# A change to a kernel

A Trainium2 kernel in raw Bass. Each change is traced through the code before it is run; then its result is given, and at the end why.

## The inputs

From the reference program:

~~~python
D_MODEL = 1024
BATCH = 1
SEQ = 512
DEPTH = 2
N_MIXERS = 2
N_NSA_LAYERS = (DEPTH + 1) // 2
N_FOX_LAYERS = DEPTH // 2
HEAD_DIM = 64
N_HEADS = D_MODEL // HEAD_DIM
HQ = N_HEADS * HEAD_DIM
NSA_GROUPS = 4
NSA_REP = N_HEADS // NSA_GROUPS
NSA_KV = NSA_GROUPS * HEAD_DIM
CMP_LEN = 32
CMP_STRIDE = 16
SEL_LEN = 64
N_SEL = 16
WINDOW = 512
PHI_HIDDEN = 256
Q_CHUNK = 64
N_BRANCH = 3
NSA_PROJ = HQ + 6 * NSA_KV + N_BRANCH * N_HEADS
FORCE_SCORE = 1e4
FOX_BLOCK = 128
FOX_PROJ = 3 * HQ + N_HEADS
D_FF = 2816
CONV_WIDTH = 3
ROPE_THETA = 10000.0
ALPHA = (2 * DEPTH) ** 0.25
BETA = (8 * DEPTH) ** -0.25
LN_EPS = 1e-5
kernel_name = "nsa_fox_interleaved_deepnorm_convffn"
_drawn_inputs = setup_inputs
def setup_inputs(seed: int = 0) -> dict:
    key = jax.random.key(seed)
    ks = jax.random.split(key, 24)
    nrm = jax.random.normal
    f32 = jnp.float32
    NA, NF = N_NSA_LAYERS, N_FOX_LAYERS
    return {
        "x": nrm(ks[0], (BATCH, SEQ, D_MODEL), f32),
        "nsa_w_in": nrm(ks[1], (NA, D_MODEL, NSA_PROJ), f32) * D_MODEL ** -0.5,
        "nsa_b_gate": nrm(ks[2], (NA, N_BRANCH * N_HEADS), f32) * 0.1,
        "nsa_pe": nrm(ks[3], (NA, CMP_LEN, HEAD_DIM), f32) * 0.1,
        "nsa_phik_w1": nrm(ks[4], (NA, CMP_LEN * HEAD_DIM, PHI_HIDDEN), f32) * (CMP_LEN * HEAD_DIM) ** -0.5,
        "nsa_phik_b1": nrm(ks[5], (NA, PHI_HIDDEN), f32) * 0.02,
        "nsa_phik_w2": nrm(ks[6], (NA, PHI_HIDDEN, HEAD_DIM), f32) * PHI_HIDDEN ** -0.5,
        "nsa_phiv_w1": nrm(ks[7], (NA, CMP_LEN * HEAD_DIM, PHI_HIDDEN), f32) * (CMP_LEN * HEAD_DIM) ** -0.5,
        "nsa_phiv_b1": nrm(ks[8], (NA, PHI_HIDDEN), f32) * 0.02,
        "nsa_phiv_w2": nrm(ks[9], (NA, PHI_HIDDEN, HEAD_DIM), f32) * PHI_HIDDEN ** -0.5,
        "nsa_w_o": nrm(ks[10], (NA, HQ, D_MODEL), f32) * HQ ** -0.5 * BETA,
        "fox_w_in": nrm(ks[11], (NF, D_MODEL, FOX_PROJ), f32) * D_MODEL ** -0.5,
        "fox_b_f": jax.random.uniform(ks[12], (NF, N_HEADS), f32, 1.0, 5.0),
        "fox_w_o": nrm(ks[13], (NF, HQ, D_MODEL), f32) * HQ ** -0.5 * BETA,
        "ffn_w_up": nrm(ks[14], (DEPTH, D_MODEL, 2 * D_FF), f32) * D_MODEL ** -0.5,
        "ffn_conv_w": nrm(ks[15], (DEPTH, CONV_WIDTH, 2 * D_FF), f32) * CONV_WIDTH ** -0.5,
        "ffn_conv_b": nrm(ks[16], (DEPTH, 2 * D_FF), f32) * 0.02,
        "ffn_w_down": nrm(ks[17], (DEPTH, D_FF, D_MODEL), f32) * D_FF ** -0.5 * BETA,
        "ln1_g": 1.0 + nrm(ks[18], (DEPTH, D_MODEL), f32) * 0.02,
        "ln1_b": nrm(ks[19], (DEPTH, D_MODEL), f32) * 0.02,
        "ln2_g": 1.0 + nrm(ks[20], (DEPTH, D_MODEL), f32) * 0.02,
        "ln2_b": nrm(ks[21], (DEPTH, D_MODEL), f32) * 0.02,
    }
def setup_inputs(seed=0):
    import zlib
    import numpy as np
    out = dict(_drawn_inputs(seed))
    spreads = {}
    factors = {'nsa_b_gate': 8.0,
     'nsa_pe': 5.609,
     'nsa_phik_w1': 2.995,
     'nsa_phik_b1': 58.251,
     'nsa_phik_w2': 2.926,
     'nsa_phiv_b1': 8.0,
     'ffn_conv_b': 6.115}
    for name, (base, spread) in spreads.items():
        noise = np.random.default_rng([zlib.crc32(name.encode()), seed]).standard_normal(out[name].shape)
        drawn = base * np.exp(spread * noise) if base else spread * noise
        out[name] = __import__('jax').numpy.asarray(drawn.astype(out[name].dtype))
    for name, factor in factors.items():
        out[name] = (out[name] * factor).astype(out[name].dtype)
    return out
~~~

## The kernel

This version passes the check below. Parts that the changes do not touch are left out, as marked.

~~~python
from contextlib import ExitStack
import concourse.bass as bass
from concourse import mybir
F32 = mybir.dt.float32
F32R = mybir.dt.float32r
BF16 = mybir.dt.bfloat16
ALU = mybir.AluOpType
ACT = mybir.ActivationFunctionType
AX = mybir.AxisListType
P = 128
D, SEQ, DEPTH = 1024, 512, 2
HD = 64
HEADS = D // HD
GROUPS, REP = 4, 4
KV = GROUPS * HD
CMP_LEN, CMP_STRIDE, PHI = 32, 16, 256
NCMP = (SEQ - CMP_LEN) // CMP_STRIDE + 1
NG = 3 * HEADS
FF = 2816
FB = FF // P
KB = D // P
QT = SEQ // P
LP = CMP_LEN // 2
ALPHA = (2 * DEPTH) ** 0.25
EPS = 1e-5
SCALE = HD ** -0.5
NEG = -1e30
FLOOR = -1e28
R = 3
C_NSA = 0
C_WO0 = C_NSA + 4 + 4 * GROUPS
C_UP0 = C_WO0 + KB
C_DN0 = C_UP0 + 2 * FB
C_FOX = C_DN0 + 3 * KB
C_WO1 = C_FOX + 3 * KB
C_UP1 = C_WO1 + KB
C_DN1 = C_UP1 + 2 * FB
C_END = C_DN1 + 3 * KB
DN_BLOCKS = (8, 8, FB - 16)
# ... lines 40 to 46 stand in the diff
def build_trunk(nc, t, out):
    with ExitStack() as ctx:
        def sb(name, shape, dt=F32):
            return ctx.enter_context(nc.sbuf_tensor(name, shape, dt))
        def sem(name):
            return ctx.enter_context(nc.semaphore(name))
        xh = sb("xh", [P, KB, SEQ], F32R)
        xl = sb("xl", [P, KB, SEQ], F32R)
        raw = sb("raw", [P, R, KB, P])
        wh = sb("wh", [P, R, KB, P], F32R)
        wl = sb("wl", [P, R, KB, P], F32R)
        work = sb("work", [P, 5 * SEQ])
# ... lines 59 to 62 left out
        onesd = sb("onesd", [P, P])
# ... lines 64 to 71 left out
        eps = sb("eps", [P, 1])
# ... lines 73 to 85 left out
        ps = ctx.enter_context(nc.psum_tensor("ps", [P, 8, 512], F32))
# ... lines 87 to 105 left out
        prologue, nsa, fox, (onat,), (gh, gl) = overlay(
# ... lines 107 to 115 left out
            [("gh", [P, FB, SEQ], F32R), ("gl", [P, FB, SEQ], F32R)])
        w1k, w1v, _, kc2, kp, wg_raw, wg_h, wg_l = prologue
        oh, ol = nsa[0:2]
        qh, ql, ka, kb, vh, vl, qf = ([nsa[2 + n], nsa[9 + n]] for n in range(7))
        cosT, sinT = nsa[16:18]
        oh2, ol2 = fox[0:2]
        fqh, fql, fkh, fkl, fvh, fvl, biasq, biask = ([fox[2 + n], fox[10 + n]] for n in range(8))
        wf_raw, wf_h, wf_l, fz, fe, fone, fcum = fox[18:25]
        xnat = z[:, :, :].rearrange("p (m a) s -> p m (a s)", m=QT)
        tmpf, rot1, rot2 = (work[:, n * SEQ:(n + 1) * SEQ] for n in range(3))
# ... lines 126 to 135 stand in the diff
        s_wu = sem("w_used")
        s_ld = [sem(f"loaded{n}") for n in range(12)]
        s_cst = sem("consts_ready")
# ... lines 139 to 160 left out
        s_pl = sem("proj_lo")
# ... lines 162 to 172 left out
        s_ol = sem("o_lo")
# ... lines 174 to 184 left out
        s_ct = sem("cmp_probs_turned")
        s_cc = sem("cmp_probs_copied")
        s_fw = sem("forget_w_split")
# ... lines 188 to 193 stand in the diff
        s_c1 = sem("conv_tap1")
        s_c2 = sem("conv_tap0")
        s_gelu = sem("gelu")
# ... lines 197 to 211 stand in the diff
        s_y = sem("affine_dve")
        s_ya = sem("affine_act")
# ... lines 214 to 219 left out
        def _(sp):
# ... lines 221 to 228 left out
            def load(c, slot, src, nk=KB):
                if not isinstance(c, int) or c >= R:
                    sp.wait_ge(s_wl, c - (R - 1))
                sp.dma_start(raw[:, slot, 0:nk, :], src).then_inc(s_raw[slot], 16)
            def cols(w, a):
                return w[:, bass.ds(a, P)].rearrange("(k p) c -> p k c", p=P)
# ... lines 235 to 277 left out
            def load_ffn(l, c_up, c_dn):
# ... lines 279 to 286 left out
                with sp.Fori(0, KB) as i:
                    for r in range(3):
                        nk = DN_BLOCKS[r]
                        src = dn[r * 8 * P:(r * 8 + nk) * P, bass.ds(i * P, P)].rearrange("(k p) c -> p k c", p=P)
                        load(c_dn + 3 * i + r, (c_dn + r) % R, src, nk)
            load_out(C_WO0, t["nsa_w_o"][0])
            load_ffn(0, C_UP0, C_DN0)
            w_fox = t["fox_w_in"][0]
            for r in range(3):
                load(C_FOX + r, (C_FOX + r) % R, cols(w_fox, r * D))
# ... lines 297 to 303 stand in the diff
                if used is not None:
                    sp.wait_ge(s_sc, used)
                sp.dma_start(biasq[par][2:4, :, :].bitcast(F32), t["cum"][0:2, bass.ds(2 * pair, 2), :]).then_inc(s_bl[par], 16)
# ... lines 307 to 314 stand in the diff
                    for r in range(3):
                        load(C_FOX + 3 * pair + r, (C_FOX + r) % R, cols(w_fox, pair * P + r * D))
                    load_rows(pair, par, NSA_UNITS + 8 * (2 * i + par + 1))
            load_out(C_WO1, t["fox_w_o"][0])
            load_ffn(1, C_UP1, C_DN1)
# ... lines 320 to 326 left out
        def _(pool):
# ... lines 328 to 341 left out
            def rope_pool(g, k):
# ... lines 343 to 347 left out
                if n:
                    pool.wait_ge(s_pl, n)
                nc.gpsimd.tensor_tensor(rot1, tmpf if k == 0 else qf[par][:, k - 2, :], cosT[:, :], ALU.mult).then_inc(s_r1, 1)
                pool.wait_ge(s_r1, rn + 1)
                pool.wait_ge(s_r2, rn + 1)
                nc.gpsimd.tensor_tensor(rot1, rot1, rot2, ALU.add).then_inc(s_r3, 1)
                pool.wait_ge(s_ph, n + 1)
                pool.wait_ge(s_r3, rn + 1)
# ... lines 356 to 365 stand in the diff
                    pool.wait_ge(s_y, 8 * n + k + 1)
                    nc.gpsimd.tensor_tensor(xl[:, k, :], z[:, k, :], xh[:, k, :].bitcast(F32), ALU.subtract).then_inc(s_xp, 1)
            for c in range(7):
                lo(c, c % R)
            for n in range(NSA_ITEMS):
# ... lines 371 to 373 left out
            los(NSA_ITEMS + 7, C_UP0 + 3 - (NSA_ITEMS + 7))
            ln_pool(0, False)
            los(C_UP0 + 3, C_DN0 - (C_UP0 + 3))
# ... lines 377 to 382 stand in the diff
            los_down(C_DN1)
            ln_pool(3, True)
        @block.scalar
        def _(act):
# ... lines 387 to 390 left out
            def landed(c):
                return sum(2 if 4 <= x < C_WO0 and (x - 4) % 4 < 2 else 1 for x in range(c + 1) if x % R == c % R)
# ... lines 393 to 397 left out
            def hi_at(base, k, i=0, step=0, nk=KB):
                c = base + k
                n = c // R + 1 + RAW_EXTRA[c % R]
                hi(c + step * i if step else c, c % R, nk, n + (step // R) * i if step else n)
# ... lines 402 to 505 left out
            for g in range(GROUPS):
                for v in range(32):
                    u, w = 32 * g + v, v % 8
                    item = (g, 3) if v < 8 else (g + 1, v // 8 - 1)
                    turned = v < 8 or g < GROUPS - 1
                    for x in ([0, 1, 2] if u == 0 else [v + 2]):
# ... lines 512 to 520 stand in the diff
                        swap_keys(item[0])
# ... lines 522 to 527 stand in the diff
                        item_hi(*item)
                    if g < GROUPS - 1 and w == 4:
# ... lines 530 to 553 stand in the diff
                    act.wait_ge(s_nrm, 8 * n + k + 1)
                    scale, bias = vecs[:, g0 + k:g0 + k + 1], vecs[:, g0 + 16 + k:g0 + 17 + k]
                    if final:
# ... lines 557 to 563 stand in the diff
                    if step:
                        hi_at(ca, 2, i, step)
                    act.wait_ge(s_wu, c + 1)
                    if not isinstance(j, int) or jj > 0:
                        act.wait_ge(s_g, jj)
                    bk = (ca - c_up) % 6
                    nc.scalar.activation(ua, ps[:, bk, :], ACT.Identity, scale=conv[:, l, 2, bass.ds(j, 1)],
                                         bias=conv[:, l, 3, bass.ds(j, 1)]).then_inc(s_c0, 1)
                    act.wait_ge(s_c2, 2 * jj + 1)
                    nc.scalar.activation(ga, ua, ACT.Gelu_apprx_tanh).then_inc(s_gelu, 1)
                    hi_at(ca, 3, i, step)
                    act.wait_ge(s_wu, c + 2)
                    nc.scalar.activation(ub, ps[:, bk + 1, :], ACT.Identity, scale=conv[:, l, 2, bass.ds(FB + j, 1)],
                                         bias=conv[:, l, 3, bass.ds(FB + j, 1)]).then_inc(s_c0, 1)
                    act.wait_ge(s_g, jj + 1)
                    nc.scalar.activation(gh[:, bass.ds(j, 1), :].rearrange("p a s -> p (a s)"), gf, ACT.Copy).then_inc(s_gh, 1)
                pair(0, c_up)
# ... lines 581 to 609 stand in the diff
            def fox_value_copy(c, n_lo, bank=BP):
                act.wait_ge(s_wu, c + 1)
                act.wait_ge(s_pl, n_lo)
                nc.scalar.activation(tmpf, ps[:, bank, :], ACT.Copy).then_inc(s_pf, 1)
            fox_value_copy(C_FOX + 2, NSA_ITEMS, BT + 1)
            act.wait_ge(s_px, NSA_ITEMS + 1)
            nc.scalar.activation(fvh[0][:, :, :], ps[:, BX, :].rearrange("p (m c) -> p m c", m=QT), ACT.Copy).then_inc(s_ph, 1)
            def fox_value_hi(par, nv, used):
                act.wait_ge(s_px, nv)
                act.wait_ge(s_pv, used)
                nc.scalar.activation(fvh[par][:, :, :], ps[:, BX, :].rearrange("p (m c) -> p m c", m=QT), ACT.Copy).then_inc(s_ph, 1)
            def fox_stages(pair, p0, i, step, first=False, more=True):
                par = p0 % 2
                U = NSA_UNITS + 8 * pair
                for v in range(8):
# ... lines 625 to 635 left out
                    if more and v in (1, 4):
# ... lines 637 to 639 left out
                        nc.scalar.activation(fqh[1 - par][:, :] if r == 0 else fkh[1 - par][:, :], ps[:, (BP, BX)[r], :], ACT.Copy,
                                             scale=SCALE if r == 0 else 1.0).then_inc(s_ph, 1)
                    if more and v in (0, 2, 5):
                        hi_at(C_FOX, 3 * (p0 + 1) + (0, 2, 5).index(v) + 2, i, 3 * step)
# ... lines 644 to 646 left out
            fox_stages(0, 0, 0, 0, first=True)
            with act.Fori(0, 3) as i:
                for r in range(2):
# ... lines 650 to 658 stand in the diff
                    act.wait_ge(s_yt, 4 * half + m + 1)
                    nc.scalar.activation(onat[:, m, half * 512:(half + 1) * 512], ps[:, 2 * m + half, :], ACT.Copy).then_inc(s_yc, 1)
        @block.tensor
        def _(pe):
            def mm3(o, ah, al, bh, bl, start, stop):
                nc.tensor.matmul(o, ah, bh, start=start, stop=False)
                nc.tensor.matmul(o, ah, bl, start=False, stop=False)
                return nc.tensor.matmul(o, al, bh, start=False, stop=stop)
            pe.wait_ge(s_ld[0], 16)
            for k in range(KB):
                for m in range(QT):
                    if k == 0:
                        pe.wait_ge(s_xn[m], 16)
                    last = nc.tensor.transpose(ps[:, k, m * P:(m + 1) * P], xnat[:, m, k * P:(k + 1) * P], ident[:, :])
                last.then_inc(s_xt, 1)
            def chunk(c, slot, bank, srch, srcl, k0=0, nk=KB, first=True, final=True):
                pe.wait_ge(s_wl, c + 1)
                for k in range(nk):
                    last = mm3(ps[:, bank, :], wh[:, slot, k, :], wl[:, slot, k, :], srch[:, k0 + k, :], srcl[:, k0 + k, :],
                               first and k == 0, final and k == nk - 1)
                last.then_inc(s_wu, 1)
            def kstep(c, slot, k, bank=BP):
                if k == 0:
                    pe.wait_ge(s_wl, c + 1)
                last = mm3(ps[:, bank, :], wh[:, slot, k, :], wl[:, slot, k, :], xh[:, k, :], xl[:, k, :], k == 0, k == KB - 1)
                if k == KB - 1:
                    last.then_inc(s_wu, 1)
# ... lines 686 to 797 left out
            def cmp_turn(H):
                pe.wait_ge(s_cp, H + 1)
                for i in range(QT):
                    last = nc.tensor.transpose(ps[0:NCMP, BX, i * P:(i + 1) * P], csm[:, i, :], ident[:, :])
                last.then_inc(s_ct, 1)
# ... lines 803 to 809 left out
            def pv(u, loc, bank, v_h, v_l, start, stop):
# ... lines 811 to 813 left out
                for kt in range(i + 1):
                    last = mm3(o, v_h[:, kt, :], v_l[:, kt, :], pth[:, b, kt * P:(kt + 1) * P], ptl[:, b, kt * P:(kt + 1) * P],
                               start and kt == 0, stop and kt == i)
                last.then_inc(s_pv, 1)
            def nsa_pv(u):
                g, v = u // 32, u % 32
                h, i, br = v // 8, v % 8 // 2, v % 2
                H = 4 * g + h
                bank = BO + H % 2
                if v % 8 == 0:
                    if H >= 2:
                        pe.wait_ge(s_ol, H - 1)
                    pe.wait_ge(s_cc, H + 1)
                if br == 0:
# ... lines 828 to 834 stand in the diff
            pe.wait_ge(s_vc, 4)
            pe.wait_ge(s_ge, 4)
            nsa_scores(0)
            nsa_scores(1)
# ... lines 839 to 846 stand in the diff
                        nsa_scores(u + 2)
                    if g < GROUPS - 1:
                        n = 4 * (g + 1) + v // 8
                        if v % 8 == 0:
# ... lines 851 to 881 stand in the diff
                    for r in range(2):
                        slot = (c_up + r) % R
                        last = mm3(ps[:, r, :], wh[:, slot, k, :], wl[:, slot, k, :], xh[:, k, :], xl[:, k, :], k == 0, k == KB - 1)
                last.then_inc(s_wu, 2)
                with pe.Fori(0, (FB - 1) // 3) as i:
                    for r in range(3):
# ... lines 888 to 905 stand in the diff
                last = mm3(ps[0:HEADS, BT, :], wf_h[:, k, :], wf_l[:, k, :], xh[:, k, :], xl[:, k, :], k == 0, k == KB - 1)
                if k == KB - 1:
                    last.then_inc(s_fp, 1)
                kstep(C_FOX, C_FOX % R, k)
                kstep(C_FOX + 1, (C_FOX + 1) % R, k, BX)
            def value_turn(n):
                pe.wait_ge(s_pf, n)
                for m in range(QT):
                    last = nc.tensor.transpose(ps[:, BX, m * P:(m + 1) * P], tmpf[:, m * P:(m + 1) * P], ident[:, :])
                last.then_inc(s_px, 1)
# ... lines 916 to 930 left out
            def fox_pv(u, v, par, pair):
                h, i = v // 4, v % 4
                if i == 0:
                    pe.wait_ge(s_ol, HEADS + 2 * pair + h - 1)
                if v == 0:
                    pe.wait_ge(s_pl, NSA_ITEMS + 3 * pair + 3)
                cs = slice(h * HD, (h + 1) * HD)
                pv(u, (v, i), BO + h, fvh[par][:, :, cs], fvl[par][:, :, cs], True, True)
            def fox_stages(pair, par, rows_next, first=False, more=True):
                U = NSA_UNITS + 8 * pair
                for v in range(8):
                    if v + 2 < 8:
                        fox_scores(U + v + 2, v + 2, par, pair, None)
                    elif more:
# ... lines 945 to 950 stand in the diff
                            if k == 0 and not r:
                                pe.wait_ge(s_pf, NSA_ITEMS + pair + 1)
                            kstep(C_FOX + 3 * (pair + 1) + r, (C_FOX + r) % R, k, (BP, BX, BP)[r])
                    turn(U + v, (v, v % 4))
                    if v == 0 and not first:
                        pe.wait_ge(s_pl, NSA_ITEMS + 3 * pair)
                        value_turn(NSA_ITEMS + pair + 1)
                    if v:
# ... lines 959 to 964 stand in the diff
            with pe.Fori(0, 3) as i:
                for r in range(2):
# ... lines 967 to 976 stand in the diff
                else:
                    pe.wait_ge(s_ya, k + 1 - k // 3)
                for m in range(QT):
                    last = nc.tensor.transpose(ps[:, 2 * m + k // 4, k % 4 * P:(k % 4 + 1) * P], z[:, k, m * P:(m + 1) * P], ident[:, :])
                    if k % 4 == 3:
# ... lines 982 to 988 stand in the diff
                dve.wait_ge(s_xh, k + 1)
                nc.vector.tensor_tensor(xl[:, k, :], ps[:, k, :], xh[:, k, :].bitcast(F32), ALU.subtract).then_inc(s_x, 1)
            dve.wait_ge(s_gw, 1)
            nc.vector.tensor_tensor(wg_l[:, :, :], wg_raw[:, :, :], wg_h[:, :, :].bitcast(F32), ALU.subtract).then_inc(s_gw, 1)
            def cmp_blocks(src):
                dve.wait_ge(s_vc, 2)
                if src:
                    dve.wait_ge(s_hid, 1)
                for g in range(GROUPS):
                    if g % 2 == 0:
                        dve.wait_ge(s_kc, 2 * src + g // 2 + 1)
# ... lines 1000 to 1099 left out
            for g in range(GROUPS):
                for v in range(32):
                    u, w = 32 * g + v, v % 8
                    H = u // 8
# ... lines 1104 to 1123 left out
                    if w == 7 and following:
                        cmp_scale(H + 1)
# ... lines 1126 to 1173 stand in the diff
                            affine(k - 1)
                        continue
# ... lines 1176 to 1178 left out
                    if k - 2 in XL_DVE:
                        dve.wait_ge(s_y, 8 * n + k - 1)
                        nc.vector.tensor_tensor(xl[:, k - 2, :], z[:, k - 2, :], xh[:, k - 2, :].bitcast(F32), ALU.subtract).then_inc(s_x, 1)
            def ffn_dve(l, c_up, c_dn, n):
# ... lines 1183 to 1189 left out
                def pair(j, bank):
                    jj = FB * l + j
                    taps(ua, j, j, bank, 2 * jj)
                    taps(ub, j, FB + j, bank + 1, 2 * jj + 1)
                    dve.wait_ge(s_gelu, jj + 1)
                    dve.wait_ge(s_c2, 2 * jj + 2)
                    nc.vector.tensor_tensor(gf, ga, ub, ALU.mult).then_inc(s_g, 1)
                    dve.wait_ge(s_gh, jj + 1)
                    sel = lambda a: a[:, bass.ds(j, 1), :].rearrange("p a s -> p (a s)")
                    nc.vector.tensor_tensor(sel(gl), gf, sel(gh).bitcast(F32), ALU.subtract).then_inc(s_gl, 1)
                pair(0, 0)
# ... lines 1201 to 1211 stand in the diff
            ln_dve(1, False)
            def fox_lo(par, r, n):
                dve.wait_ge(s_ph, n + 1)
                if r == 0:
                    nc.vector.scalar_tensor_tensor(out=fql[par][:, :], in0=ps[:, BP, :], scalar=SCALE, in1=fqh[par][:, :].bitcast(F32),
                                                   op0=ALU.mult, op1=ALU.subtract).then_inc(s_pl, 1)
                elif r == 1:
                    nc.vector.tensor_tensor(fkl[par][:, :], ps[:, BX, :], fkh[par][:, :].bitcast(F32), ALU.subtract).then_inc(s_pl, 1)
                else:
                    nc.vector.tensor_tensor(fvl[par][:, :, :], ps[:, BX, :].rearrange("p (m c) -> p m c", m=QT), fvh[par][:, :, :].bitcast(F32),
                                            ALU.subtract).then_inc(s_pl, 1)
            hs = slice(0, HEADS)
            dve.wait_ge(s_fp, 1)
            nc.vector.tensor_scalar(fz[hs, :], ps[hs, BT, :], bf[:, 0:1], None, ALU.add).then_inc(s_fd, 1)
            dve.wait_ge(s_fa, 2)
# ... lines 1227 to 1242 stand in the diff
            unit_max(NSA_UNITS + 1, (1, 1))
            unit_scale(NSA_UNITS, (0, 0), False)
            def fox_stages(pair, par, first=False, more=True):
# ... lines 1246 to 1312 left out
~~~

## The check

Each version is built for the chip and then run in the instruction-level simulator with its race detector on. The run must end, and the outputs must be finite and agree with the reference within bounds. A version can fail by a data race, a semaphore race, a deadlock, NaN or inf, wrong values, a read of memory that it has not written, or a refusal by the build. The simulator fills memory that was never written with NaN and refuses most reads of bytes that still belong to an earlier tile. The race detector takes semaphore waits and drains, with what follows from them, as order. Queue order serves between TensorE's matmuls and transposes, except in the row-tile case below; on another engine it does not order a compute instruction's write after an earlier compute instruction's read, whatever the distance. It also counts as data races, when nothing orders them, two engines on one PSUM bank and 32-partition quadrant, reads included; two matmuls from different row tiles of one tiling mode into one bank and quadrant; and two Pool instructions in which different Q7 cores both read or both write the same 16 partitions, the cores being counted from each operand's start partition. A wait on an engine's compute instruction covers its earlier compute instructions. Most reads of SBUF or PSUM bytes last written under another tensor's name are refused, padding included.

## Change 1, to the kernel above

~~~diff
--- before.py
+++ after.py
@@ -40,7 +40,7 @@
 NSA_UNITS = HEADS * QT * 2
 FOX_UNITS = HEADS * QT
 NSA_ITEMS = 4 * GROUPS
-Z0 = 8
+NSHIFT = 5
 FOX_STEPS = [(0, 4), (4, 8), (8, 11), (11, 14), (14, 16), (16, 18), (18, 21), (21, 24)]
 XL_DVE = (4, 7)
 XL_POOL = tuple(k for k in range(KB) if k not in XL_DVE)
@@ -126,10 +126,12 @@
         pct = work[:, 3 * SEQ:5 * SEQ].rearrange("p (a s) -> p a s", a=2)
         ua, ub, ga, gf = (work[:, n * SEQ:(n + 1) * SEQ] for n in range(4))
         zsum = work[:, 4 * SEQ:5 * SEQ]
-        sq = work[:, 0:4 * SEQ].rearrange("p (a s) -> p a s", a=4)
-        std = zsum
-        rstd = work[:, 1 * SEQ:2 * SEQ]
+        sq = work[:, 0:2 * SEQ].rearrange("p (a s) -> p a s", a=2)
+        sqsum, shift = (work[:, n * SEQ:(n + 1) * SEQ] for n in (2, 3))
+        rstd, std, var, delta = work[:, 0:SEQ], sqsum, shift, zsum
         BP, BX, BS, BT, BO = 0, 1, 2, 4, 6
+        B_SHIFT, B_DELTA, B_SQ = 3, 4, 5
+        B_DOWN = 6
         s_raw = [sem(f"raw_landed{n}") for n in range(R)]
         s_wh = sem("w_hi")
         s_wl = sem("w_lo")
@@ -188,6 +190,7 @@
         s_fp = sem("forget_products")
         s_fa = sem("forget_act_steps")
         s_fd = sem("forget_dve_steps")
+        s_fm = sem("forget_ones")
         s_cd = sem("cum_stored")
         s_bl = [sem(f"cum_rows{p}") for p in range(2)]
         s_c0 = sem("conv_tap2")
@@ -197,15 +200,23 @@
         s_g = sem("gated")
         s_gh = sem("gated_hi")
         s_gl = sem("gated_lo")
-        s_zs0 = sem("zsum_cleared")
-        s_z1 = sem("z_first")
-        s_z2 = sem("z_second")
+        s_za = sem("z_from_lo")
+        s_zb = sem("z_from_x")
+        s_z1 = sem("z_whole")
         s_zs = sem("z_summed")
-        s_mean = sem("mean")
-        s_cent = sem("centred")
+        s_m1 = sem("shift_product")
+        s_shift = sem("shift")
+        s_cent = sem("shifted")
         s_sq = sem("squared")
-        s_sp = sem("squares_paired")
-        s_var = sem("variance")
+        s_acc = sem("squares_summed")
+        s_pa = sem("squares_product")
+        s_m2 = sem("delta_products")
+        s_e = sem("mean_square")
+        s_dl = sem("delta_copied")
+        s_d2 = sem("delta_squared")
+        s_vr = sem("variance")
+        s_sub = sem("centred_dve")
+        s_subp = sem("centred_pool")
         s_std = sem("std")
         s_rstd = sem("rstd")
         s_nrm = sem("normed")
@@ -297,7 +308,10 @@
             sp.wait_ge(s_wu, C_FOX)
             sp.dma_start(wf_raw[:, :, :], w_fox[:, 3 * D:3 * D + HEADS].rearrange("(k p) c -> p k c", p=P)).then_inc(s_ld[6], 16)
             sp.dma_start(bf[:, :], t["fox_b_f"].rearrange("a h -> h a")).then_inc(s_ld[6], 16)
-            sp.wait_ge(s_fd, 12)
+            for r in range(3):
+                load(C_FOX + 3 + r, (C_FOX + r) % R, cols(w_fox, P + r * D))
+            sp.wait_ge(s_fd, 7)
+            sp.wait_ge(s_fm, 5)
             sp.dma_start(t["cum"].rearrange("r h s -> h r s"), cstack[0:HEADS, :, :].bitcast(F32)).then_inc(s_cd, 16)
             sp.wait_ge(s_cd, 16)
             def load_rows(pair, par, used):
@@ -307,8 +321,6 @@
                 sp.dma_start(biask[par][0:2, :, :].bitcast(F32), t["cum"][2:4, bass.ds(2 * pair, 2), :]).then_inc(s_bl[par], 16)
             load_rows(0, 0, None)
             load_rows(1, 1, None)
-            for r in range(3):
-                load(C_FOX + 3 + r, (C_FOX + r) % R, cols(w_fox, P + r * D))
             with sp.Fori(0, 3) as i:
                 for par in range(2):
                     pair = 2 * i + par + 2
@@ -356,10 +368,11 @@
                 dh, dl = (ka[par][:, 0, :], ka[par][:, 1, :]) if k == 0 else (qh[par][:, k - 2, :], ql[par][:, k - 2, :])
                 nc.gpsimd.tensor_tensor(dl, rot1, dh.bitcast(F32), ALU.subtract).then_inc(s_pl, 1)
             def ln_pool(n, final):
-                for m in range(KB // 2):
-                    pool.wait_ge(s_sq, 8 * n + 2 * m + 2)
-                    a = 2 * (m % 2)
-                    nc.gpsimd.tensor_tensor(sq[:, a, :], sq[:, a, :], sq[:, a + 1, :], ALU.add).then_inc(s_sp, 1)
+                pool.wait_ge(s_dl, n + 1)
+                for k in range(NSHIFT, KB):
+                    pool.wait_ge(s_cent, 8 * n + k + 1)
+                    pool.wait_ge(s_sq, 8 * n + k + 1)
+                    nc.gpsimd.tensor_tensor(z[:, k, :], z[:, k, :], delta, ALU.subtract).then_inc(s_subp, 1)
                 if final:
                     return
                 for k in XL_POOL:
@@ -377,6 +390,8 @@
             los_down(C_DN0)
             los(C_FOX, 3)
             ln_pool(1, False)
+            for ones in (fone[:, :], *(b[par][0:4, :, :].bitcast(F32) for par in range(2) for b in (biasq, biask))):
+                nc.gpsimd.memset(ones, 1.0).then_inc(s_fm, 1)
             los(C_FOX + 3, C_UP1 + 3 - (C_FOX + 3))
             ln_pool(2, False)
             los(C_UP1 + 3, C_DN1 - (C_UP1 + 3))
@@ -512,9 +527,6 @@
                         uu = 32 * g + x
                         if uu < NSA_UNITS:
                             unit_exp(uu, (uu, uu % 8 // 2))
-                    if w == 0:
-                        act.wait_ge(s_ct, u // 8 + 1)
-                        nc.scalar.activation(pct[0:NCMP, u // 8 % 2, :], ps[0:NCMP, BX, :], ACT.Copy).then_inc(s_cc, 1)
                     if w == 6 and u + 2 < NSA_UNITS:
                         cmp_exp(u // 8 + 1)
                     if w == 5 and turned and item[1] == 0:
@@ -522,6 +534,9 @@
                     if g < GROUPS - 1 and w == 7:
                         item_copy(g + 1, v // 8)
                     unit_hi(u, (u, w // 2))
+                    if w == 0:
+                        act.wait_ge(s_ct, u // 8 + 1)
+                        nc.scalar.activation(pct[0:NCMP, u // 8 % 2, :], ps[0:NCMP, BX, :], ACT.Copy).then_inc(s_cc, 1)
                     if w == 1 and u > 8:
                         head_hi(u - 1, (u // 8 - 1) % 2, (u // 8 - 1) % 2, (u // 8 - 1) // 2)
                     if turned and w == (2 if item[1] == 1 else 3):
@@ -530,24 +545,38 @@
                         c = 4 + 4 * (g + 1) + v // 8
                         hi(c + 2, (c + 2) % R)
             head_hi(NSA_UNITS, 1, 1, KB - 1)
-            def out_act(c0):
+            def shift_act(n):
+                act.wait_ge(s_m1, n + 1)
+                nc.scalar.activation(shift, ps[:, B_SHIFT, :], ACT.Copy, scale=KB / NSHIFT).then_inc(s_shift, 1)
+            def square(n, k):
+                act.wait_ge(s_cent, 8 * n + k + 1)
+                if k >= 2:
+                    act.wait_ge(s_acc, 6 * n + max(k - 2, 1))
+                nc.scalar.activation(sq[:, k % 2, :], z[:, k, :], ACT.Square).then_inc(s_sq, 1)
+            def out_act(c0, n):
                 with act.Fori(0, 2) as i:
                     for r in range(3):
                         hi_at(c0, r + 2, i, 3)
-                for j in range(6, KB + 1):
-                    hi_at(c0, j + 2)
+                shift_act(n)
+                for k in range(4):
+                    square(n, k)
+                hi_at(c0, 8)
+                square(n, 4)
+                square(n, 5)
+                hi_at(c0, 9)
+                square(n, 6)
+                hi_at(c0, 10)
+                square(n, 7)
             def ln_act(n, final):
                 g0 = (n // 2) * 8 + (0 if n % 2 == 0 else 32)
-                for k in range(KB):
-                    act.wait_ge(s_cent, 8 * n + k + 1)
-                    if k >= 4:
-                        act.wait_ge(s_var, 4 * n + k // 2 - 1)
-                    nc.scalar.activation(sq[:, k % 4, :], z[:, k, :], ACT.Square).then_inc(s_sq, 1)
+                act.wait_ge(s_m2, 3 * n + 3)
+                nc.scalar.activation(delta, ps[:, B_DELTA, :], ACT.Copy).then_inc(s_dl, 1)
+                nc.scalar.activation(var, ps[:, B_DELTA, :], ACT.Square).then_inc(s_d2, 1)
+                act.wait_ge(s_vr, n + 1)
+                nc.scalar.activation(std, var, ACT.Sqrt, bias=eps[:, 0:1]).then_inc(s_std, 1)
                 if n == 1:
                     act.wait_ge(s_ld[6], 64)
                     nc.scalar.activation(wf_h[:, :, :], wf_raw[:, :, :], ACT.Copy).then_inc(s_fw, 1)
-                act.wait_ge(s_var, 4 * n + KB // 2)
-                nc.scalar.activation(std, ps[:, 7, :], ACT.Sqrt, bias=eps[:, 0:1]).then_inc(s_std, 1)
                 for k in range(KB):
                     if final and k in (3, 6):
                         continue
@@ -557,7 +586,7 @@
                         nc.scalar.activation(z[:, k, :], z[:, k, :], ACT.Identity, scale=scale, bias=bias).then_inc(s_ya, 1)
                     else:
                         nc.scalar.activation(xh[:, k, :], z[:, k, :], ACT.Identity, scale=scale, bias=bias).then_inc(s_xh, 1)
-            def ffn_act(l, c_up, c_dn):
+            def ffn_act(l, c_up, c_dn, n):
                 def pair(j, ca, i=0, step=0):
                     c = ca + step * i
                     jj = FB * l + j
@@ -581,29 +610,47 @@
                 with act.Fori(0, (FB - 1) // 3) as i:
                     for r in range(3):
                         pair(1 + 3 * i + r, c_up + 2 + 2 * r, i, 6)
-                with act.Fori(0, KB - 1) as i:
+                def dn_hi(j, r, i=0, step=0):
+                    if j < KB - 1 or r == 0:
+                        hi_at(c_dn + 3 * j, r + 2, i, step, DN_BLOCKS[(r + 2) % 3])
+                    elif l == 0:
+                        hi_at(c_dn + 3 * KB, r - 1)
+                with act.Fori(0, KB - 3) as i:
                     for r in range(3):
-                        hi_at(c_dn, r + 2, i, 3, DN_BLOCKS[(r + 2) % 3])
-                hi_at(c_dn + 3 * (KB - 1), 2, nk=DN_BLOCKS[2])
+                        dn_hi(0, r, i, 3)
+                dn_hi(5, 0)
+                shift_act(n)
+                for k in range(4):
+                    square(n, k)
+                dn_hi(5, 1)
+                square(n, 4)
+                dn_hi(5, 2)
+                dn_hi(6, 0)
+                square(n, 5)
+                dn_hi(6, 1)
+                dn_hi(6, 2)
+                dn_hi(7, 0)
+                square(n, 6)
+                dn_hi(7, 1)
+                dn_hi(7, 2)
                 if l == 0:
-                    hi_at(c_dn + 3 * KB, 0)
-                    hi_at(c_dn + 3 * KB, 1)
                     hi_at(c_dn + 3 * KB, 2)
-            out_act(C_WO0)
+                square(n, 7)
+            out_act(C_WO0, 0)
             ln_act(0, False)
-            ffn_act(0, C_UP0, C_DN0)
+            ffn_act(0, C_UP0, C_DN0, 1)
             ln_act(1, False)
-            act.wait_ge(s_fd, 6)
+            act.wait_ge(s_fd, 1)
             nc.scalar.activation(fe[0:HEADS, :], fz[0:HEADS, :], ACT.Abs).then_inc(s_fa, 1)
             act.wait_ge(s_fa, 1)
             nc.scalar.activation(fe[0:HEADS, :], fe[0:HEADS, :], ACT.Exp, scale=-1.0).then_inc(s_fa, 1)
             act.wait_ge(s_wu, C_FOX + 1)
             nc.scalar.activation(fqh[0][:, :], ps[:, BP, :], ACT.Copy, scale=SCALE).then_inc(s_ph, 1)
-            act.wait_ge(s_fd, 7)
+            act.wait_ge(s_fd, 2)
             nc.scalar.activation(fe[0:HEADS, :], fe[0:HEADS, :], ACT.Ln).then_inc(s_fa, 1)
             act.wait_ge(s_wu, C_FOX + 2)
             nc.scalar.activation(fkh[0][:, :], ps[:, BX, :], ACT.Copy).then_inc(s_ph, 1)
-            act.wait_ge(s_fd, 9)
+            act.wait_ge(s_fd, 4)
             nc.scalar.activation(cstack[0:HEADS, 0, :], fcum[0:HEADS, :], ACT.Copy).then_inc(s_fa, 1)
             hi_at(C_FOX, 3)
             hi_at(C_FOX, 4)
@@ -650,9 +697,9 @@
                     fox_stages(1 + r + 2 * i, 1 + r, i, 2)
             fox_stages(7, 7, 0, 0, more=False)
             head_hi(NSA_UNITS + FOX_UNITS, 1, 1, KB - 1, oh2)
-            out_act(C_WO1)
+            out_act(C_WO1, 2)
             ln_act(2, False)
-            ffn_act(1, C_UP1, C_DN1)
+            ffn_act(1, C_UP1, C_DN1, 3)
             ln_act(3, True)
             for half in range(2):
                 for m in range(0, QT, 2):
@@ -828,7 +875,7 @@
                     nc.tensor.matmul(ps[0:HD, bank, i * P:(i + 1) * P], vcd[:, g, :], pct[0:NCMP, H % 2, i * P:(i + 1) * P], start=True, stop=False)
                 cs = slice(br * HD, (br + 1) * HD)
                 pv(u, (u, i), bank, vh[g % 2][:, :, cs], vl[g % 2][:, :, cs], False, br == 1)
-            pe.wait_ge(s_cst, 2)
+            pe.wait_ge(s_cst, 3)
             pe.wait_ge(s_cmpr, 2)
             cmp_scores(0)
             item_steps(3)
@@ -839,8 +886,6 @@
             for g in range(GROUPS):
                 for v in range(32):
                     u = 32 * g + v
-                    if v % 8 == 0:
-                        cmp_turn(u // 8)
                     if v % 8 == 4 and u + 4 < NSA_UNITS:
                         cmp_scores(u // 8 + 1)
                     if u + 2 < NSA_UNITS:
@@ -851,31 +896,50 @@
                             pe.wait_ge(s_pf, n)
                         kstep(4 + n, (4 + n) % R, v % 8)
                     turn(u, (u, v % 8 // 2))
+                    if v % 8 == 0:
+                        cmp_turn(u // 8)
                     if u:
                         nsa_pv(u - 1)
                     if v % 8 == 1 and (g < GROUPS - 1 or v == 1):
                         pe.wait_ge(s_cc, u // 8 + 1)
                         item_turn(*((g + 1, v // 8 - 1) if v > 1 else (g, 3)))
             nsa_pv(NSA_UNITS - 1)
-            def out_pe(c0, heads, zb, oh, ol):
-                pe.wait_ge(s_ol, heads)
-                def one(j, ca, i, step):
-                    bank = (ca - c0) % 3
-                    pe.wait_ge(s_z1, zb + j - 2)
-                    chunk(ca + step * i if step else ca, ca % R, bank, oh, ol)
-                with pe.Fori(0, 2) as i:
-                    for r in range(3):
-                        one(3 * i + r, c0 + r, i, 3)
-                for j in range(6, KB):
-                    one(j, c0 + j, 0, 0)
+            def mean_matmul(bank, src, start, stop, done):
+                nc.tensor.matmul(ps[:, bank, :], onesd[:, :], src, start=start, stop=stop).then_inc(done, 1)
+            def ln_step(n, j, kk):
+                if (j, kk) == (NSHIFT, 3):
+                    pe.wait_ge(s_zs, 4 * (n + 1))
+                    mean_matmul(B_SHIFT, zsum, True, True, s_m1)
+                if (j, kk) == (KB - 1, 1):
+                    pe.wait_ge(s_cent, 8 * n + 6)
+                    mean_matmul(B_DELTA, z[:, 5, :], True, False, s_m2)
+                if (j, kk) == (KB - 1, 6):
+                    pe.wait_ge(s_cent, 8 * n + 7)
+                    mean_matmul(B_DELTA, z[:, 6, :], False, False, s_m2)
+                    pe.wait_ge(s_acc, 6 * (n + 1))
+                    mean_matmul(B_SQ, sqsum, True, False, s_pa)
             def ln_pe(n):
+                pe.wait_ge(s_cent, 8 * (n + 1))
+                mean_matmul(B_DELTA, z[:, 7, :], False, True, s_m2)
+                pe.wait_ge(s_sq, 8 * (n + 1))
+                mean_matmul(B_SQ, sq[:, 1, :], False, True, s_e)
+            def out_pe(c0, heads, n, oh, ol):
+                pe.wait_ge(s_ol, heads - 2)
                 pe.wait_ge(s_ld[2], 16)
-                pe.wait_ge(s_zs, 8 * (n + 1))
-                nc.tensor.matmul(ps[:, 6, :], onesd[:, :], zsum, start=True, stop=True).then_inc(s_mean, 1)
-                for m in range(KB // 2):
-                    pe.wait_ge(s_sp, 4 * n + m + 1)
-                    nc.tensor.matmul(ps[:, 7, :], onesd[:, :], sq[:, 2 * (m % 2), :], start=(m == 0), stop=(m == KB // 2 - 1)).then_inc(s_var, 1)
-            def ffn_pe(l, c_up, c_dn, fresh, zb):
+                for j in range(KB):
+                    c, bank = c0 + j, j % 3
+                    if j >= 3:
+                        pe.wait_ge(s_z1, 8 * n + j - 2)
+                    pe.wait_ge(s_wl, c + 1)
+                    for k in range(KB):
+                        if j == 0 and k == KB - 1:
+                            pe.wait_ge(s_ol, heads)
+                        last = mm3(ps[:, bank, :], wh[:, c % R, k, :], wl[:, c % R, k, :], oh[:, k, :], ol[:, k, :], k == 0, k == KB - 1)
+                        if k == KB - 1:
+                            last.then_inc(s_wu, 1)
+                        ln_step(n, j, k)
+                ln_pe(n)
+            def ffn_pe(l, c_up, c_dn, fresh, n):
                 pe.wait_ge(s_wl, c_up + 2)
                 for k in range(KB):
                     x_fresh(fresh, k)
@@ -888,18 +952,30 @@
                         for b in range(2):
                             c = c_up + 2 + 2 * r + b
                             chunk(c + 6 * i, c % R, (c - c_up) % 6, xh, xl)
-                pe.wait_ge(s_gl, FB * (l + 1))
-                with pe.Fori(0, KB // 2) as i:
+                def down(j, bank, i=0, first=False):
+                    if not first:
+                        pe.wait_ge(s_z1, 8 * n + j + i - 1)
+                    for r in range(3):
+                        c = c_dn + 3 * j + r
+                        if first:
+                            pe.wait_ge(s_gl, FB * l + 8 * r + DN_BLOCKS[r])
+                        pe.wait_ge(s_wl, c + 3 * i + 1)
+                        for k in range(DN_BLOCKS[r]):
+                            kk = 8 * r + k
+                            last = mm3(ps[:, bank, :], wh[:, c % R, k, :], wl[:, c % R, k, :], gh[:, kk, :], gl[:, kk, :], kk == 0, kk == FB - 1)
+                            if k == DN_BLOCKS[r] - 1:
+                                last.then_inc(s_wu, 1)
+                            if isinstance(i, int):
+                                ln_step(n, j, kk)
+                down(0, B_DOWN, first=True)
+                with pe.Fori(0, 2) as i:
                     for q in range(2):
-                        for r in range(3):
-                            c = c_dn + 3 * q + r
-                            if r == 0:
-                                pe.wait_ge(s_z1, zb + 2 * i + q - 1)
-                            chunk(c + 6 * i, c % R, q, gh, gl, k0=8 * r, nk=DN_BLOCKS[r], first=r == 0, final=r == 2)
-            out_pe(C_WO0, HEADS, Z0, oh, ol)
-            ln_pe(0)
-            ffn_pe(0, C_UP0, C_DN0, 1, Z0 + 8)
-            ln_pe(1)
+                        down(1 + q, B_DOWN + 1 - q, 2 * i)
+                for j in range(5, KB):
+                    down(j, B_DOWN + j % 2)
+                ln_pe(n)
+            out_pe(C_WO0, HEADS, 0, oh, ol)
+            ffn_pe(0, C_UP0, C_DN0, 1, 1)
             pe.wait_ge(s_fw, 2)
             for k in range(KB):
                 x_fresh(2, k)
@@ -945,6 +1021,8 @@
                         fox_scores(U + v + 2, v - 6, 1 - par, pair + 1, rows_next)
                     if more:
                         for s in range(*FOX_STEPS[v]):
+                            if first and s < KB:
+                                continue
                             r, k = s // KB, s % KB
                             if k == 0 and r:
                                 pe.wait_ge(s_pl, NSA_ITEMS + 3 * (pair + 1) + r - 1)
@@ -959,6 +1037,9 @@
                         fox_pv(U + v - 1, v - 1, par, pair)
                     elif not first:
                         fox_pv(U - 1, 7, 1 - par, pair - 1)
+            pe.wait_ge(s_pl, NSA_ITEMS + 1)
+            for k in range(KB):
+                kstep(C_FOX + 3, C_FOX % R, k)
             fox_scores(NSA_UNITS, 0, 0, 0, 32)
             fox_scores(NSA_UNITS + 1, 1, 0, 0, None)
             fox_stages(0, 0, 32, first=True)
@@ -967,10 +1048,8 @@
                     fox_stages(1 + r + 2 * i, (1 + r) % 2, 32 * (2 + i))
             fox_stages(7, 1, None, more=False)
             fox_pv(NSA_UNITS + FOX_UNITS - 1, 7, 1, 7)
-            out_pe(C_WO1, 2 * HEADS, Z0 + 16, oh2, ol2)
-            ln_pe(2)
-            ffn_pe(1, C_UP1, C_DN1, 3, Z0 + 24)
-            ln_pe(3)
+            out_pe(C_WO1, 2 * HEADS, 2, oh2, ol2)
+            ffn_pe(1, C_UP1, C_DN1, 3, 3)
             for k in range(KB):
                 if k in (3, 6):
                     pe.wait_ge(s_y, 3 * KB + k // 3)
@@ -982,7 +1061,7 @@
                         last.then_inc(s_yt, 1)
         @block.vector
         def _(dve):
-            nc.vector.memset(eps[:, :], EPS).then_inc(s_z1, Z0)
+            nc.vector.memset(eps[:, :], EPS).then_inc(s_cst, 1)
             dve.wait_ge(s_ld[0], 16)
             nc.vector.tensor_copy(identb[:, :], ident[:, :]).then_inc(s_cst, 1)
             for k in range(KB):
@@ -1126,48 +1205,78 @@
                     if w == 1 and u > 8:
                         head_lo(H, (H - 1) % 2, (H - 1) % 2, (H - 1) // 2)
             head_lo(HEADS, 1, 1, KB - 1)
-            def z_one(c, j, bank, zn):
-                xs = lambda a: a[:, bass.ds(j, 1), :].rearrange("p a s -> p (a s)")
-                dve.wait_ge(s_wu, c + 1)
-                nc.vector.scalar_tensor_tensor(out=xs(z), in0=xs(xh).bitcast(F32), scalar=ALPHA, in1=ps[:, bank, :],
-                                               op0=ALU.mult, op1=ALU.add).then_inc(s_z1, 1)
-                dve.wait_ge(s_z1, Z0 + zn + 1)
-                nc.vector.scalar_tensor_tensor(out=xs(z), in0=xs(xl).bitcast(F32), scalar=ALPHA, in1=xs(z),
-                                               op0=ALU.mult, op1=ALU.add).then_inc(s_z2, 1)
-                dve.wait_ge(s_z2, zn + 1)
-                nc.vector.tensor_tensor(zsum, zsum, xs(z), ALU.add).then_inc(s_zs, 1)
+            def z_sum(n, j):
+                dve.wait_ge(s_z1, 8 * n + j + 1)
+                if j > 1:
+                    dve.wait_ge(s_zs, 4 * n + j - 1)
+                nc.vector.tensor_tensor(zsum, z[:, 0, :] if j == 1 else zsum, z[:, j, :], ALU.add).then_inc(s_zs, 1)
+            def square_sum(n, k):
+                dve.wait_ge(s_sq, 8 * n + k + 1)
+                if k > 1:
+                    dve.wait_ge(s_acc, 6 * n + k - 1)
+                nc.vector.tensor_tensor(sqsum, sq[:, 0, :] if k == 1 else sqsum, sq[:, k % 2, :], ALU.add).then_inc(s_acc, 1)
+            def statistics(n, whole):
+                dve.wait_ge(s_shift, n + 1)
+                for k in range(KB):
+                    if k >= 3:
+                        square_sum(n, k - 2)
+                    if k == KB - 1:
+                        square_sum(n, k - 1)
+                    if k >= NSHIFT:
+                        whole(k)
+                        dve.wait_ge(s_z1, 8 * n + k + 1)
+                    nc.vector.tensor_tensor(z[:, k, :], z[:, k, :], shift, ALU.subtract).then_inc(s_cent, 1)
             def out_dve(c0, n):
-                nc.vector.memset(zsum, 0.0).then_inc(s_zs0, 1)
-                dve.wait_ge(s_zs0, n + 1)
-                with dve.Fori(0, 2) as i:
-                    for r in range(3):
-                        z_one(c0 + 3 * i + r, 3 * i + r, r, 8 * n + 3 * i + r)
-                for j in range(6, KB):
-                    z_one(c0 + j, j, j % 3, 8 * n + j)
-            def forget_setup():
-                nc.vector.memset(fone[:, :], 1.0).then_inc(s_fd, 1)
-                for par in range(2):
-                    nc.vector.memset(biasq[par][0:4, :, :].bitcast(F32), 1.0).then_inc(s_fd, 1)
-                    nc.vector.memset(biask[par][0:4, :, :].bitcast(F32), 1.0).then_inc(s_fd, 1)
-                dve.wait_ge(s_fw, 1)
-                nc.vector.tensor_tensor(wf_l[:, :, :], wf_raw[:, :, :], wf_h[:, :, :].bitcast(F32), ALU.subtract).then_inc(s_fw, 1)
+                def from_x(j):
+                    nc.vector.tensor_scalar(z[:, j, :], xl[:, j, :].bitcast(F32), ALPHA, None, ALU.mult).then_inc(s_za, 1)
+                    dve.wait_ge(s_za, 4 * n + j + 1)
+                    nc.vector.scalar_tensor_tensor(out=z[:, j, :], in0=xh[:, j, :].bitcast(F32), scalar=ALPHA, in1=z[:, j, :],
+                                                   op0=ALU.mult, op1=ALU.add).then_inc(s_zb, 1)
+                def whole(j):
+                    dve.wait_ge(s_wu, c0 + j + 1)
+                    dve.wait_ge(s_zb, 4 * n + j + 1)
+                    nc.vector.tensor_tensor(z[:, j, :], z[:, j, :], ps[:, j % 3, :], ALU.add).then_inc(s_z1, 1)
+                for j in range(3):
+                    from_x(j)
+                for j in range(NSHIFT):
+                    whole(j)
+                    if j:
+                        z_sum(n, j)
+                    if j < NSHIFT - 1:
+                        from_x(3 + j)
+                from_x(KB - 1)
+                statistics(n, whole)
             def ln_dve(n, final):
                 g0 = (n // 2) * 8 + (0 if n % 2 == 0 else 32)
-                dve.wait_ge(s_mean, n + 1)
-                for k in range(KB):
-                    nc.vector.tensor_tensor(z[:, k, :], z[:, k, :], ps[:, 6, :], ALU.subtract).then_inc(s_cent, 1)
-                if n == 1:
-                    forget_setup()
+                def less_delta(k):
+                    dve.wait_ge(s_sq, 8 * n + k + 1)
+                    nc.vector.tensor_tensor(z[:, k, :], z[:, k, :], delta, ALU.subtract).then_inc(s_sub, 1)
+                dve.wait_ge(s_cent, 8 * (n + 1))
+                dve.wait_ge(s_dl, n + 1)
+                less_delta(0)
+                dve.wait_ge(s_d2, n + 1)
+                dve.wait_ge(s_e, n + 1)
+                nc.vector.tensor_tensor(var, ps[:, B_SQ, :], var, ALU.subtract).then_inc(s_vr, 1)
+                less_delta(1)
+                less_delta(2)
                 dve.wait_ge(s_std, n + 1)
                 nc.vector.reciprocal(rstd, std).then_inc(s_rstd, 1)
                 dve.wait_ge(s_rstd, n + 1)
-                dve.wait_ge(s_cent, 8 * (n + 1))
                 def affine(k):
                     nc.vector.tensor_scalar(z[:, k, :], z[:, k, :], vecs[:, g0 + k:g0 + k + 1], vecs[:, g0 + 16 + k:g0 + 17 + k],
                                             ALU.mult, ALU.add).then_inc(s_y, 1)
                 for k in range(KB + 2):
                     if k < KB:
+                        if k < NSHIFT:
+                            dve.wait_ge(s_sub, NSHIFT * n + k + 1)
+                        else:
+                            dve.wait_ge(s_subp, (KB - NSHIFT) * n + k - NSHIFT + 1)
                         nc.vector.tensor_tensor(z[:, k, :], z[:, k, :], rstd, ALU.mult).then_inc(s_nrm, 1)
+                    if n == 1 and k == 0:
+                        dve.wait_ge(s_fw, 1)
+                        nc.vector.tensor_tensor(wf_l[:, :, :], wf_raw[:, :, :], wf_h[:, :, :].bitcast(F32), ALU.subtract).then_inc(s_fw, 1)
+                    if 3 <= k + 3 < NSHIFT:
+                        less_delta(k + 3)
                     if final:
                         if k - 1 in (3, 6):
                             dve.wait_ge(s_nrm, 8 * n + k)
@@ -1201,11 +1310,15 @@
                 with dve.Fori(0, (FB - 1) // 3) as i:
                     for r in range(3):
                         pair(1 + 3 * i + r, (2 + 2 * r) % 6)
-                nc.vector.memset(zsum, 0.0).then_inc(s_zs0, 1)
-                dve.wait_ge(s_zs0, n + 1)
-                with dve.Fori(0, KB // 2) as i:
-                    for q in range(2):
-                        z_one(c_dn + 6 * i + 3 * q + 2, 2 * i + q, q, 8 * n + 2 * i + q)
+                def whole(j, bank):
+                    dve.wait_ge(s_wu, c_dn + 3 * j + 3)
+                    nc.vector.scalar_tensor_tensor(out=z[:, j, :], in0=z[:, j, :], scalar=ALPHA, in1=ps[:, bank, :],
+                                                   op0=ALU.mult, op1=ALU.add).then_inc(s_z1, 1)
+                for j in range(NSHIFT):
+                    whole(j, B_DOWN + j % 2)
+                    if j:
+                        z_sum(n, j)
+                statistics(n, lambda j: whole(j, B_DOWN + j % 2))
             out_dve(C_WO0, 0)
             ln_dve(0, False)
             ffn_dve(0, C_UP0, C_DN0, 1)
@@ -1227,16 +1340,17 @@
             nc.vector.tensor_scalar(fe[hs, :], fe[hs, :], 1.0, None, ALU.add).then_inc(s_fd, 1)
             fox_lo(0, 0, NSA_ITEMS)
             dve.wait_ge(s_fa, 3)
-            dve.wait_ge(s_fd, 7)
+            dve.wait_ge(s_fd, 2)
             nc.vector.scalar_tensor_tensor(out=fz[hs, :], in0=fz[hs, :], scalar=0.0, in1=fe[hs, :], op0=ALU.min, op1=ALU.subtract).then_inc(s_fd, 1)
-            dve.wait_ge(s_fd, 8)
+            dve.wait_ge(s_fd, 3)
+            dve.wait_ge(s_fm, 1)
             nc.vector.tensor_tensor_scan(fcum[hs, :], fone[hs, :], fz[hs, :], 0.0, ALU.mult, ALU.add).then_inc(s_fd, 1)
             fox_lo(0, 1, NSA_ITEMS + 1)
             dve.wait_ge(s_fa, 4)
-            dve.wait_ge(s_fd, 9)
+            dve.wait_ge(s_fd, 4)
             nc.vector.tensor_tensor(cstack[hs, 1, :], fcum[hs, :], cstack[hs, 0, :].bitcast(F32), ALU.subtract).then_inc(s_fd, 1)
             nc.vector.tensor_scalar(cstack[hs, 2, :], cstack[hs, 0, :].bitcast(F32), -1.0, None, ALU.mult).then_inc(s_fd, 1)
-            dve.wait_ge(s_fd, 10)
+            dve.wait_ge(s_fd, 5)
             nc.vector.tensor_scalar(cstack[hs, 3, :], cstack[hs, 1, :].bitcast(F32), -1.0, None, ALU.mult).then_inc(s_fd, 1)
             fox_lo(0, 2, NSA_ITEMS + 2)
             unit_max(NSA_UNITS, (0, 0))
~~~

### Trace

1. The hunks in order:
 - Constants: `Z0` leaves, `NSHIFT = 5` comes.
 - `work` views (five 512-column parts): `sq` parts 0-1, `sqsum`/`std` 2, `shift`/`var` 3, `zsum`/`delta` 4, `rstd` 0. New banks are 3, 4, 5, and 6/7 for down.
 - Semaphores: `s_fm` and the new LN set.
 - SP: chunks C_FOX+3..5 load earlier; waits are `s_fd` 7 and `s_fm` 5.
 - Pool: `ln_pool` subtracts `delta` from z 5-7; Pool memsets the ones.
 - ACT: the `pct` copy follows `unit_hi`; `shift_act` and `square` are woven into `out_act` and the down loop; `s_fd` is renumbered.
 - PE: `s_cst` 3, `cmp_turn` after `turn`, mean matmuls inside `out_pe` and `down`, C_FOX+3 projected early.
 - DVE: `eps` counts on `s_cst`; z is built in place; statistics and `ln_dve` are new.

2. Arithmetic. `shift` is onesd·zsum·8/5 over blocks 0-4, their mean if onesd is 1/1024 (its load is left out, but the old mean used it so). After subtraction those blocks sum to zero apart from rounding, so blocks 5, 6, 7 suffice for `delta`. `sqsum` takes squares 0..6 through six adds and `sq[:, 1, :]` adds square 7. Variance is E minus delta squared. This agrees with the reference.

3. Does the moved `cmp_turn` deadlock? At w=0 PE does turn(u), then cmp_turn; ACT does unit_hi(u), then waits `s_ct`. The orders match. nsa_pv(8H) at v=1 waits `s_cc` H+1, after both. `pct[H%2]` is rewritten only after `s_ct` H+1, behind PE's pv matmuls of head H-2. Closed.

4. `s_cst`: the old wait was 2, eps adds one, and PE waits 3, the full total. Other waits on it, if any, are in omitted lines. ACT reads eps after `s_vr`, a later DVE increment.

5. Early `out_pe`: `s_ol` ≥ heads-2 = 14 gives oh/ol blocks 0..6, and k=7 waits 16. Bank 0's last readers lie behind PE's own earlier waits. Banks 1 and 2 start after the full wait.

6. Out-projection cycle, relative chunks, R=3. ACT hi up to 7 needs chunk 4 used. `shift_act` needs `s_m1`, issued in chunk 5 at k=3 after `s_zs` 4(n+1), which DVE reaches after chunk 4. Squares 0..3 need cent 1..4 and acc 1; DVE issues acc 1 at k=3 after sq 2. hi 8 needs chunk 5. square(5) needs cent 6 (chunk 5) and acc 3, issued at k=5. hi 9 needs chunk 6; square(6) needs cent 7 and acc 4. PE chunk 7, k=6 waits cent 7 and acc 6; acc 6 needs sq 7 = square(6), which stands before hi 10 (needs chunk 7). DVE does square_sum(6) before whole(7). No cycle.

7. Down cycle. The five-trip loop ends with hi 16; dn_hi(5,0) makes 17, needing chunk 14. `s_m1` comes in chunk 15. dn_hi(5,1) 18 needs 15; 19 needs 16; 20 needs 17; square(5) needs chunk 17. 21, 22, 23 need 18, 19, 20; square(6) needs chunk 20. Hi 24 needs chunk 21, whose k=6 waits acc 6, met by square(6) already issued. Hi 25 and 26 follow, then square(7). For l=1 the extra chunks drop out. Block counts `(r+2)%3` fit; the Pool lo of C_FOX..+2 precedes ln_pool(1).

8. Down banks and waits. Block j uses bank 6+j%2: in the Fori q=0 gives j=1 or 3 in bank 7, q=1 gives j=2 or 4 in bank 6. Wait 8n+j-1 means whole(j-2) has read that bank. `s_gl` waits are 8, 16, 22 (plus 22l). Up banks 0-5 are disjoint, so down(0) beside the last pairs does not collide. Banks 3-5 are reused after `s_zs`/`s_cent`, behind the taps.

9. Is `sq` overwritten too soon? square(2), square(3) wait acc 1 (both buffers read); square(4) waits acc 2, and square(7) acc 5, the add that read square 5. Part 0 becomes `rstd` after `s_std`, behind `s_e`, for which PE waited acc 6. Part 2 becomes `std` after `s_vr`, behind both B_SQ matmuls. Part 3 becomes `var` after `s_m2` 3n+3, for which PE waited cent 8(n+1), so every `shift` read is done.

10. Part 4: `delta` is written after `s_m2`, behind the B_SHIFT read of `zsum`. The next `z_sum` follows DVE's waits on `s_sub` and `s_subp`, so the `delta` reads are over. FFN `ua..gf` return only after `s_wu` and all `s_nrm`. sqsum over `ga` is written after `s_gh`, for which ACT waited `s_g`.

11. z itself. DVE's subtract on z 0-4 overwrites what `z_sum` read: `s_shift` implies `s_zs` 4(n+1). less_delta waits `s_cent` and `s_sq`; Pool waits `s_dl`, behind all three DELTA reads. Multiplication waits `s_sub` 5n+k+1 or `s_subp` 3n+k-4; less_delta 3 and 4 are issued at k=0 and 1, before k=3. The final pass has the same counts.

12. Does down's `whole` use the right z? It scales z, the affine output left in fp32 (Pool's xl subtraction waits `s_y` on it). `s_wu` implies that PE had fresh xl, so the Pool reads and `s_y` are ordered. In `out_dve`, from_x uses xl, xh; counts `4n+j+1` suit n=0 and 2 with eight each.

13. Forget counts: fz 1, fe+1 2, fz-min 3, scan 4, cstack 5, 6, 7; the ACT waits 1, 2, 4 fit and SP's 7 fits. fone is the first memset, `s_fm` 1. Pool's memsets follow `s_dl` 2, so gh/gl reads under that storage have completed; SP overwrites bias rows after `s_fm` 5.

14. Early C_FOX+3: slot C_FOX%3; bank 0 is free by `s_pl` NSA_ITEMS+1. hi(C_FOX+3) follows `s_fd` 4, which needs nothing from this step. The skipped steps also drop the `s_pf` wait that could guard bank 5, where the first values sat. DVE issues fox_lo(0,2) before unit_max, and that needs PE's value_turn, which waits `s_pf`; so the first fox `turn` comes later anyway. The call itself is in omitted lines. SP's load of C_FOX+5 needs `s_wl` C_FOX+3, given before ln_pool(1).

15. Operands: each DVE op has at most one PSUM input, Pool touches only SBUF, and means are fp32 into one bank. Bank 5's group stays open across other banks only.

16. No fault is found. The riskiest new access is PE's wait for six square sums inside the last chunk; it is closed by square(6) standing before the `hi_at` that waits for that chunk. Leftover risk is in unseen `s_cst` waits and the unseen value_turn call. The forecast is a pass.

Verdict before the run: it passes the check (chance of passing: 85 in 100).

### Result

The version passed the check.

## Why change 1 passed

A near version failed with a data race:

~~~text
PsumBankConflict: PSUM bank conflict (core 0): PE WRITE(ps) and the earlier Activation READ(ps) both use PSUM bank 0, partitions 0-31, and nothing orders them: the earlier instruction is Activation instruction #555 and engine PE is only synchronized with Activation instructions through #554.
Prior Instruction I-2268 : ACT Activation out=[dt.float32@work_set:[[2560, 128], [1, 512]]] in=[dt.float32@ps_set:[[4096, 128], [1, 512]], dt.float32@conv_set:R[Activation_tmp_2260][[352, 128], [1, 1]], dt.float32@conv_set:R[Activation_tmp_2266][[352, 128], [1, 1]], 0] func=ActivationFunctionType.Identity  update:S[conv_tap2]++1
[cut]
~~~

From that version to this one (the hunks that bear on the fault; 4 others are left out):

~~~diff
--- before.py
+++ after.py
@@ -131,4 +131,6 @@
         rstd, std, var, delta = work[:, 0:SEQ], sqsum, shift, zsum
         BP, BX, BS, BT, BO = 0, 1, 2, 4, 6
+        B_SHIFT, B_DELTA, B_SQ = 3, 4, 5
+        B_DOWN = 6
         s_raw = [sem(f"raw_landed{n}") for n in range(R)]
         s_wh = sem("w_hi")
@@ -951,5 +953,5 @@
                             c = c_up + 2 + 2 * r + b
                             chunk(c + 6 * i, c % R, (c - c_up) % 6, xh, xl)
-                def down(j, i=0, first=False, bank=0):
+                def down(j, bank, i=0, first=False):
                     if not first:
                         pe.wait_ge(s_z1, 8 * n + j + i - 1)
@@ -966,10 +968,10 @@
                             if isinstance(i, int):
                                 ln_step(n, j, kk)
-                down(0, first=True)
+                down(0, B_DOWN, first=True)
                 with pe.Fori(0, 2) as i:
                     for q in range(2):
-                        down(1 + q, 2 * i, bank=1 - q)
+                        down(1 + q, B_DOWN + 1 - q, 2 * i)
                 for j in range(5, KB):
-                    down(j, bank=j % 2)
+                    down(j, B_DOWN + j % 2)
                 ln_pe(n)
             out_pe(C_WO0, HEADS, 0, oh, ol)
@@ -1314,8 +1316,8 @@
                                                    op0=ALU.mult, op1=ALU.add).then_inc(s_z1, 1)
                 for j in range(NSHIFT):
-                    whole(j, j % 2)
+                    whole(j, B_DOWN + j % 2)
                     if j:
                         z_sum(n, j)
-                statistics(n, lambda j: whole(j, j % 2))
+                statistics(n, lambda j: whole(j, B_DOWN + j % 2))
             out_dve(C_WO0, 0)
             ln_dve(0, False)
~~~

The easiest break is the first down block. The old code waited `pe.wait_ge(s_gl, FB * (l + 1))`, all 22 pairs of the layer, before any down matmul. The new `down(0, ..., first=True)` starts its first chunk after only `FB * l + 8` pairs. Up pairs 3, 6, ..., 21 sit in banks 0 and 1, so pair 21's ACT read of bank 0 can be outstanding when that chunk starts.

This version writes the block to `B_DOWN = 6`. The up pairs use banks 0 to 5 only, and earlier head reads of bank 6 lie behind `pe.wait_ge(s_ol, heads)` in `out_pe`.

The near version called `down(0, first=True)` with default `bank=0`. Its message shows a PE write to bank 0 with nothing ordering it after an ACT `Identity` that updates `conv_tap2`. That is the tap-2 activation of a pair in bank 0, likely pair 21; the message prints no pair number. The deciding rule is the check's: two engines on one bank and quadrant need an order, reads included. The Trainium skill's PSUM page says such collisions are real errors on trn2.

The means moved to banks 3, 4 and 5, out of the down banks 6 and 7. They start at blocks 5 and 7, after block 0's third chunk has waited for all 22 pairs.

The trace in hindsight. The forecast was right. Step 8 decided it: up banks 0 to 5 are disjoint from 6 and 7, so `down(0)` beside the last pairs cannot collide, and the near run confirms that hazard. Recounted, the `s_gl` waits are 8, 16 and 22 plus 22l, and wait 8n+j-1 covers block j-2. Step 16 named the six-sum wait as riskiest, whereas the near run points to the bank choice. Step 4's full total of 3, step 5's earlier readers of bank 0 and step 14's `value_turn` call rested on left-out lines. The pass settles the open doubts on `s_cst` and that call for the simulator only.

To carry over. When one wait for all producers is split so that an accumulation starts early, list the PSUM banks that the unfinished producers' readers still use, and check that the early block's bank is not among them.
